# Transformer block: gated linear attention, block attention, cross-attention, routed experts

A Trainium2 kernel in Tile, and a series of changes to it. Each change is traced through the code, then its result is given.

The kernel runs one block on 512 tokens of width 1024, as four tiles of 128 rows. Most projections split fp32 operands into a rounded `F32R` high part and a remainder and sum three TensorE products in PSUM; ScalarE and VectorE evacuate the banks, GpSimd does some elementwise work, and the sync queue issues most loads. Large tiles come from `bp` (48 slots), medium ones from `mp` (13), and PSUM tiles from `pp` (8 slots of one bank each). Generators such as `project` and `c_bcast` are advanced between other steps to set the code order, and the framework derives the semaphores from each tile's reads and writes in that order. In the routing part, `c_route` picks two experts per token, `c_code` gives each a slot code, and `c_gather` collects expert inputs by one-hot matmuls accumulated in `g0`.

## The inputs

The reference program's inputs, by name, type and shape:

~~~text
x: float32 [1, 512, 1024]
mem: float32 [1, 256, 1024]
g_mem: float32 [1024]
rel_bias: float32 [32, 8]
g_mix: float32 [1, 1024]
w_in: float32 [1, 1024, 5136]
w_alpha_up: float32 [1, 16, 256]
b_alpha: float32 [1, 256]
g_gla_head: float32 [1, 4, 128]
w_proj_gla: float32 [1, 512, 1024]
w_proj_moba: float32 [1, 512, 1024]
w_out: float32 [1, 1024, 1024]
g_cross: float32 [1, 1024]
w_cq: float32 [1, 1024, 512]
w_ckv: float32 [1, 1024, 1024]
w_co: float32 [1, 512, 1024]
g_moe: float32 [1, 1024]
w_router_group: float32 [1, 1024, 4]
b_router_group: float32 [1, 4]
w_router_expert: float32 [1, 1024, 32]
b_router_expert: float32 [1, 32]
w_exp_gate: float32 [1, 32, 1024, 512]
w_exp_up: float32 [1, 32, 1024, 512]
w_exp_down: float32 [1, 32, 512, 1024]
g_final: float32 [1024]
~~~

## The kernel

This version passes the check below. Parts that the changes do not touch are left out, as marked.

~~~python
import math
from contextlib import ExitStack
from itertools import islice
import numpy as np
import concourse.bass as bass
import concourse.tile as tile
from concourse import mybir
from concourse._compat import with_exitstack
F32 = mybir.dt.float32
F32R = mybir.dt.float32r
BF16 = mybir.dt.bfloat16
I16 = mybir.dt.int16
I32 = mybir.dt.int32
U8 = mybir.dt.uint8
U32 = mybir.dt.uint32
AF = mybir.ActivationFunctionType
ALU = mybir.AluOpType
AX = mybir.AxisListType
P = 128
T = 512
NT = T // P
D = 1024
KD = D // P
NE = 32
CAP = 64
ESTR = 512
NX = (2 * T) // CAP
MASKED = -1.0e30
LOWEST = -3.0e38
EPS = 1e-6
def _t5_buckets():
    n = np.arange(256)
    nf = np.maximum(n, 1).astype(np.float32)
    large = 16 + (np.log(nf / np.float32(16)) / np.float32(math.log(8.0)) * np.float32(16)).astype(np.int32)
    large = np.minimum(large, 31)
    return np.where(n < 16, n, large)
def _shape_constants():
# ... lines 38 to 43 left out
    keep = np.concatenate(
        [np.eye(P, dtype=np.float32), np.tile(row, (P, 1)), (ESTR * (p // CAP) + p % CAP).astype(np.float32)[:, None]], axis=1
# ... lines 46 to 53 left out
C_KEEP, C_EARLY = _shape_constants()
def bcast_rows(ap, n):
    return bass.AP(tensor=ap.tensor, offset=ap.offset, ap=[[0, P], [1, n]])
@with_exitstack
def block_kernel(ctx, tc, x, mem, g_mem, rel_bias, g_mix, w_in, w_alpha_up, b_alpha, g_gla_head, w_proj_gla,
# ... lines 59 to 62 left out
    V, S, G, PE, SY = nc.vector, nc.scalar, nc.gpsimd, nc.tensor, nc.sync
# ... lines 64 to 67 left out
    cp = ctx.enter_context(tc.tile_pool(name="cp", bufs=1))
    bp = ctx.enter_context(tc.tile_pool(name="bp", bufs=NB))
    mp = ctx.enter_context(tc.tile_pool(name="mp", bufs=MB))
    sp = ctx.enter_context(tc.tile_pool(name="sp", bufs=4))
    pp = ctx.enter_context(tc.tile_pool(name="pp", bufs=8, space=bass.MemoryType.PSUM))
    dp = ctx.enter_context(tc.tile_pool(name="dp", bufs=1, space=bass.MemoryType.DRAM))
    ctx.enter_context(tc.manual_schedule(engines=MANUAL))
    def blk(name, shape, dt=F32):
        return bp.tile([P] + list(shape), dt, tag="b", name=name)
    def med(name, shape, dt=F32, parts=P):
        return mp.tile([parts] + list(shape), dt, tag="m", name=name)
    def small(name, shape, dt=F32):
        few = math.prod(shape) <= 8
        return sp.tile([P] + list(shape), dt, tag="few" if few else f"s_{name}", name=name, bufs=NS if few else 1)
    def ps(name, shape, parts=P):
        return pp.tile([parts] + list(shape), F32, tag="p", name=name)
    def cut(b):
        at = [0]
        def take(shape, dt=F32):
            size = math.prod(shape) * mybir.dt.size(dt) // 4
            o, at[0] = at[0], at[0] + size
            ap = b[:, o:at[0]]
            if dt != F32:
                ap = ap.bitcast(dt)
            return ap.rearrange("p (a b) -> p a b", b=shape[-1]) if len(shape) > 1 else ap
        return take
    def rows2(name, n, w=T, dt=F32):
        per = 1024 // w
        b = [blk(f"{name}{i}", [per, w], dt) for i in range(-(-n // per))]
        return [b[k // per][:, k % per, :] for k in range(n)]
    def hilo(name, n=KD, w=T):
        return rows2(name + "h", n, w, F32R), rows2(name + "l", n, w, F32R)
    def f(ap):
        return ap.bitcast(F32)
    def mm3(o, lh, ll, rh, rl, first, last):
        PE.matmul(o, lh, rh, start=first, stop=False)
        PE.matmul(o, lh, rl, start=False, stop=False)
        PE.matmul(o, ll, rh, start=False, stop=last)
    def mm(o, l, r, first=True, last=True, **kw):
        PE.matmul(o, l, r, start=first, stop=last, **kw)
    def tcol(t):
        return slice(t * P, (t + 1) * P)
    marks = set()
    def weave(main, fill):
        for req in main:
            if isinstance(req, str):
# ... lines 114 to 121 left out
    def drain(*gens):
        for g in gens:
            for _ in g:
                pass
    def steps(g, n):
        for _ in range(n):
            next(g, None)
    plan, loaded, ready, used = [], [], [], [0]
    def wview(w):
        return w.rearrange("(k p) n -> p k n", p=P)
    def add_feat(w, c0, nt):
        for i in range(nt):
            plan.append((wview(w)[:, :, c0 + i * P:c0 + (i + 1) * P], KD, P))
    def add_rows(w, c0, n, kparts=(4, 4)):
        kk = 0
        for kn in kparts:
            plan.append((wview(w)[:, kk:kk + kn, c0:c0 + n], kn, n))
            kk += kn
# ... lines 140 to 157 left out
    for c in range(2):
        for q in range(2):
            plan.append((wview(w_co)[:, 2 * q:2 * q + 2, 512 * c:512 * c + 512], 2, 512))
    def split(hi, lo, src, eng=V):
        S.activation(hi, src, AF.Copy)
        eng.tensor_tensor(lo, src, f(hi), op=ALU.subtract)
    def wload(n):
        while len(loaded) < min(n, len(plan)):
            src, k, w = plan[len(loaded)]
            raw = blk("wraw", [k, w])
            SY.dma_start(raw, src)
            loaded.append(raw)
    def wsplit(n, eng=V):
        wload(n)
        while len(ready) < min(n, len(plan)):
            _, k, w = plan[len(ready)]
            hi, lo = blk("whi", [k, w], F32R), blk("wlo", [k, w], F32R)
            split(hi, lo, loaded[len(ready)], eng)
            ready.append((hi, lo))
    def wnext(k, n):
        i = used[0]
        assert plan[i][1:] == (k, n), (i, plan[i][1:], k, n)
        used[0] += 1
        wload(i + 1 + AHEAD)
        wsplit(i + 1 + SAHEAD)
        return ready[i]
    keep = cp.tile([P, C_KEEP.shape[1]], F32, name="keep")
    x_in = [blk(f"xi{t}", [D]) for t in range(NT)]
    g_row = bp.tile([1, D], F32, tag="b", name="g_row")
# ... lines 187 to 211 left out
    neghalf = cp.tile([P, 4], F32, name="neghalf")
    ones_c = cp.tile([P, 1], BF16, name="ones_c")
# ... lines 214 to 221 left out
    def keep_warm(n):
        o = ps("warm", [P])
        for _ in range(n):
            mm(o, ones_b, ones_b)
# ... lines 226 to 246 left out
    def norm_rows(rows, gain):
        return scaled_rows(rows, rms_scale(rows), gain)
    def scaled_rows(rows, r, gain):
        xr = blk("xr", [D])
        V.scalar_tensor_tensor(xr, rows, r, gain, op0=ALU.mult, op1=ALU.mult)
        return xr
    class Feat:
        def __init__(self, name, n=KD, w=T):
            self.per = 1024 // w
            self.hb = [blk(f"{name}h{i}", [self.per, w], F32R) for i in range(n // self.per)]
            self.lb = [blk(f"{name}l{i}", [self.per, w], F32R) for i in range(n // self.per)]
            self.hi = [self.hb[k // self.per][:, k % self.per, :] for k in range(n)]
            self.lo = [self.lb[k // self.per][:, k % self.per, :] for k in range(n)]
        def put(self, k0, cols, src):
            parts = [((k0 + j) // self.per, src[:, j:j + self.per, :]) for j in range(0, src.shape[1], self.per)]
            for b, part in parts:
                S.activation(self.hb[b][:, :, cols], part, AF.Copy)
            for b, part in parts:
                V.tensor_tensor(self.lb[b][:, :, cols], part, f(self.hb[b][:, :, cols]), op=ALU.subtract)
    def to_feat(xr, dst, t, between=lambda: None):
        for h in range(2):
            if h:
                between()
            t_ps = ps("tps", [4, P])
            for j in range(4):
                PE.transpose(t_ps[:, j, :], xr[:, (4 * h + j) * P:(4 * h + j + 1) * P], ident)
            dst.put(4 * h, tcol(t), t_ps)
    def feat(o, wh, wl, xh, xl, us=0.65):
        nk = len(xh)
        for k in range(nk):
            mm3(o, wh[:, k, :], wl[:, k, :], xh[k], xl[k], k == 0, k == nk - 1)
            yield us
    def in_feat(n, evac, src, mark=None, w=T):
        for i in range(n):
            wh, wl = wnext(KD, P)
            o = ps("fo", [w])
            yield from feat(o, wh, wl, src.hi, src.lo, 0.65 * w / T)
            evac(i, o)
        marks.add(mark)
    def in_rows(evac, src, nt=NT, mark=None):
        acc = [ps(f"ro{t}", [512]) for t in range(nt)]
        kk = 0
        for kn in WIDE:
            wh, wl = wnext(kn, 512)
            for t in range(nt):
                for k in range(kk, kk + kn):
                    mm3(acc[t], src.hi[k][:, tcol(t)], src.lo[k][:, tcol(t)], wh[:, k - kk, :], wl[:, k - kk, :], k == 0,
                        k == KD - 1)
                    yield 0.65
                if kk + kn == KD:
                    evac(t, acc[t])
            kk += kn
        marks.add(mark)
# ... lines 300 to 318 left out
    r1 = []
    def between():
        r1.append(rms_scale(x_in[1]))
        wsplit(2)
# ... lines 323 to 360 left out
    tbd = dp.tile([8, P, 384], F32, name="tbd")
    tbias = []
    def load_bias():
        SY.dma_start(tbd, tb.rearrange("h (a u) -> h a u", a=1).to_broadcast([8, P, 384]))
        tbias.extend(rows2("tbias", 8, 256))
        tap = tbd[:, :, :]
        for h in range(8):
            SY.dma_start(tbias[h], bass.AP(tensor=tap.tensor, offset=tap.offset + 127 + P * 384 * h,
                                           ap=[[383, P], [1, 256]]))
# ... lines 370 to 396 left out
    def project():
        yield from in_feat(2, lambda i, o: S.activation(qk[2 + i], o, AF.Copy), hT)
        yield from in_feat(2, lambda i, o: S.activation(qk[i], o, AF.Copy, scale=0.125), hT, mark="qk")
        yield from in_rows(lambda t, o: S.activation(vg[t], o, AF.Copy), hT, mark="v")
        yield from in_feat(4, keys, hT)
        yield from in_feat(4, queries, hT)
        vm.extend(rows2("vm", NT))
        yield from in_rows(lambda t, o: S.activation(vm[t], o, AF.Copy), hT)
    gla_out = []
    def gla():
        at_ps = ps("at_ps", [T], parts=16)
        for t in range(NT):
            PE.transpose(at_ps[:, tcol(t)], alr[:, t, :], ident)
        alrT = med("alrT", [T], parts=17)
        G.memset(alrT, 1.0)
        V.tensor_copy(alrT[0:16, :], at_ps)
        ghb = med("ghb", [512])
        SY.dma_start(ghb, bcast_rows(g_gla_head, 512))
        yield 2.0
        loga = blk("loga", [NT, 256])
        zz, ab = [], []
        for i in range(2):
            z_ps = ps("z_ps", [2, 256])
            for j in range(2):
                mm(z_ps[:, j, :], alrT[:, tcol(2 * i + j)], wup)
            zz.append(z_ps.rearrange("p a b -> p (a b)"))
            ab.append(med("tmp", [512]))
            S.activation(ab[i], zz[i], AF.Abs)
        for i in range(2):
            S.activation(ab[i], ab[i], AF.Exp, scale=-1.0)
        for i in range(2):
            S.activation(ab[i], ab[i], AF.Ln, bias=1.0)
            V.scalar_tensor_tensor(loga[:, 2 * i:2 * i + 2, :].rearrange("p a b -> p (a b)"), zz[i], 0.0, ab[i],
                                   op0=ALU.min, op1=ALU.subtract)
        att = [blk(f"att{i}", [2, NT, P]) for i in range(2)]
        for i in range(2):
            G.memset(att[i], 0.0)
        yield "qk"
        q3, k4s, decs, st = [None] * 2, [None] * 2, [None] * 2, [None] * 2
        def c3(ap):
            return ap.rearrange("p (c t) -> p c t", t=64)
        for hp in range(2):
            b_ps = ps("b_ps", [T])
            for t in range(NT):
                mm(b_ps[:, tcol(t)], loga[:, t, tcol(hp)], tri)
            b_sb, dm, q1, k2 = rows2(f"gw{hp}", 4)
            q3[hp] = med("q3", [512])
            k4s[hp] = k4 = med("k4", [512])
            S.activation(b_sb, b_ps, AF.Copy, scale=1.0 / 16.0)
            bv = c3(b_sb)
            V.tensor_tensor(c3(dm), bv, bv[:, :, 31:32].to_broadcast([P, 8, 64]), op=ALU.subtract)
            S.activation(q1, dm, AF.Exp)
            S.activation(k2, dm, AF.Exp, scale=-1.0)
            V.tensor_tensor(q1, qk[hp], q1, op=ALU.mult)
            V.tensor_tensor(k2, qk[2 + hp], k2, op=ALU.mult)
            V.tensor_tensor(c3(dm), bv[:, :, 63:64].to_broadcast([P, 8, 64]), bv, op=ALU.subtract)
            S.activation(k4, dm, AF.Exp)
            V.tensor_tensor(k4, qk[2 + hp], k4, op=ALU.mult)
            decs[hp] = dec = small("dec", [8])
            S.activation(dec, bv[:, :, 63], AF.Exp)
            S.activation(q3[hp], b_sb, AF.Exp)
            V.tensor_tensor(q3[hp], qk[hp], q3[hp], op=ALU.mult)
            yield 6.0
            for half in range(2):
                sl = slice(64 * half, 64 * half + 64)
                a_ps = ps("a_ps", [NT, P])
                for t in range(NT):
                    mm(a_ps[:, t, :], k2[sl, tcol(t)], q1[sl, tcol(t)])
                V.copy_predicated(att[hp][:, half], gmask, a_ps)
            yield 1.0
            kr_ps = ps("kr_ps", [NT, P])
            for t in range(NT):
                PE.transpose(kr_ps[:, t, :], k4[:, tcol(t)], ident)
            kr = med("kr", [NT, P])
            V.tensor_copy(kr, kr_ps)
            yield GF[hp]
            yield "v"
            st[hp] = blk(f"st{hp}", [8, P])
            kv_ps = [ps(f"kv{i}", [4, P]) for i in range(2)]
            for c in range(7):
                rs = slice(64 * (c % 2), 64 * (c % 2) + 64)
                for half in range(2):
                    h = 2 * hp + half
                    mm(kv_ps[c % 2][64 * half:64 * half + 64, c // 2, :], kr[rs, c // 2, 64 * half:64 * half + 64],
                       vg[c // 2][rs, tcol(h)], skip_group_check=True)
            for c in range(7):
                kv = kv_ps[c % 2][:, c // 2, :]
                if c == 0:
                    V.tensor_copy(st[hp][:, 1, :], kv)
                else:
                    V.scalar_tensor_tensor(st[hp][:, c + 1, :], st[hp][:, c, :], dec[:, c:c + 1], kv, op0=ALU.mult,
                                           op1=ALU.add)
            yield 2.0
        for t in range(NT):
            G.tensor_tensor(rg[t], rg[t], ghb, op=ALU.mult)
        def finish(t, ot):
            t_ps = ps("ogt", [4, P])
            for h in range(4):
                PE.transpose(t_ps[:, h, :], ot[:, h, :], ident)
            og.put(0, tcol(t), t_ps)
        og = Feat("og", 4)
        gla_out.append(og)
        prev = None
        for t in range(NT):
            o_ps = [ps(f"o_ps{half}", [2, P]) for half in range(2)]
            sq = med("tmp", [4, P])
            for half in range(2):
                sl = slice(64 * half, 64 * half + 64)
                for hp in range(2):
                    h = 2 * hp + half
                    o = o_ps[half][:, hp, :]
                    mm(o, att[hp][:, half, t, :], vg[t][:, tcol(h)], True, False, skip_group_check=True)
                    for c in (2 * t, 2 * t + 1):
                        if c:
                            rs = slice(64 * (c % 2), 64 * (c % 2) + 64)
                            mm(o[rs], q3[hp][sl, c * 64:(c + 1) * 64], st[hp][sl, c, :], False, c == 2 * t + 1,
                               skip_group_check=True)
                S.activation(sq[:, half:4:2, :], o_ps[half], AF.Square)
            ss = small("ss4", [4])
            V.tensor_reduce(ss, sq, axis=AX.X, op=ALU.add)
            V.tensor_scalar(ss, ss, 1.0 / 128, EPS, op0=ALU.mult, op1=ALU.add)
            rr = small("rr4", [4])
            G.tensor_tensor(rr, ss, neghalf, op=ALU.pow)
            ot = med("ot", [4, P])
            for h in range(4):
                V.scalar_tensor_tensor(ot[:, h, :], o_ps[h % 2][:, h // 2, :], rr[:, h:h + 1], rg[t][:, tcol(h)],
                                       op0=ALU.mult, op1=ALU.mult)
            yield 2.5
            if prev:
# ... lines 526 to 528 left out
        finish(*prev)
    fill = project()
    weave(gla(), fill)
    load_bias()
    drain(fill)
    og = gla_out[0]
    om = Feat("om", 4)
    zg, zm = [], []
    def gates():
        for z in (zg, zm):
            z.extend(rows2("z", 8))
            yield from in_feat(8, lambda i, o: S.activation(z[i], o, AF.Copy), hT)
    def moba():
        def scores(hp, i):
            L = (i + 1) * P
            far = max(i - 1, 0) * P
            res = []
            for half in range(2):
                h = 2 * hp + half
                s_ps = ps("s_ps", [max(L, 256)])
                for part in range(2):
                    mm(s_ps, qmT[h][:, tcol(i)], kmT[h][part][:, 0:max(L, 256)], part == 0, part == 1)
                s_ps = s_ps[:, 0:L]
                pr = med("pr", [512])
                mx = small("mx", [2])
                if far:
# ... lines 555 to 567 left out
        def normalise(i, res):
            for pr, sm in res:
                if i > 1:
                    V.tensor_tensor(sm[:, 0:1], sm[:, 0:1], sm[:, 1:2], op=ALU.add)
                ri = small("ri", [1])
                V.reciprocal(ri, sm[:, 0:1])
                V.tensor_scalar(pr[:, 0:(i + 1) * P], pr[:, 0:(i + 1) * P], ri, None, op0=ALU.mult)
# ... lines 575 to 644 left out
    def out_half(c):
        wos = [wnext(2, 512) for q in range(4)]
        def part(o, t, ks):
            for k in ks:
                mm3(o, mT.hi[k][:, tcol(t)], mT.lo[k][:, tcol(t)], wos[k // 2][0][:, k % 2, :],
                    wos[k // 2][1][:, k % 2, :], k == 0, k == KD - 1)
        early = 2 if c == 0 else 0
# ... lines 652 to 654 left out
        for t in range(NT):
            if t < early:
                part(o[t], t, [KD - 1])
            else:
                o.append(ps("xo", [512]))
                part(o[t], t, range(KD))
            xs = x_sb[t][:, 512 * c:512 * c + 512]
            V.tensor_tensor(xs, o[t], xs, op=ALU.add)
            yield t
    drain(out_half(0))
# ... lines 665 to 668 left out
    for t in out_half(1):
        rows[t] = norm_rows(x_sb[t], gcr)
        if t:
            to_feat(rows[t - 1], hc, t - 1)
    kc = [blk(f"kc{q}", [4, 256], F32R) for q in range(2)]
    fill = in_feat(4, lambda h, o: split(kc[0][:, h, :], kc[1][:, h, :], o), mn, w=256)
    for _ in range(16):
        next(fill)
    to_feat(rows[NT - 1], hc, NT - 1)
    drain(fill)
    qc = hilo("qc", 4)
    def queries(h, o):
        split(qc[0][h], qc[1][h], o)
        if h == 1:
            S.activation(small("warm", [1]), neghalf[:, 0:1], AF.Exp)
        wsplit(used[0] + QW[h])
    drain(in_feat(4, queries, hc))
    wr = route([KD, 40])
    G.memset(wr[:, :, 4:8], 0.0)
    SY.dma_start(wr[:, :, 0:4], w_router_group[0].rearrange("(k p) n -> p k n", p=P))
    SY.dma_start(wr[:, :, 8:40], w_router_expert[0].rearrange("(k p) n -> p k n", p=P))
    rbias = route([40])
    G.memset(rbias[:, 4:8], LOWEST)
    SY.dma_start(rbias[:, 0:4], bcast_rows(b_router_group, 4))
    SY.dma_start(rbias[:, 8:40], bcast_rows(b_router_expert, 32))
    gmo = med("gmo", [P])[0:8, :]
    SY.dma_start(gmo, g_moe[0].rearrange("(k p) -> k p", p=P))
    gps = ps("gps", [8])
    PE.transpose(gps, gmo, ident[0:8, 0:8])
    gcol = cp.tile([P, KD], F32, name="gcol")
    V.tensor_copy(gcol, gps)
    gmo2 = med("gmo2", [256])[0:4, :]
    SY.dma_start(gmo2, g_moe[0].rearrange("(q p) -> q p", p=256))
    gps2 = ps("gps2", [2, 4])
    for j in range(2):
        PE.transpose(gps2[:, j, :], gmo2[:, j:256:2], ident[0:4, 0:4])
    gfeat = cp.tile([P, KD], F32, name="gfeat")
    V.tensor_copy(gfeat.rearrange("p (q j) -> p j q", j=2), gps2)
    V.tensor_tensor(wr, wr, gcol.rearrange("p (k a) -> p k a", a=1).to_broadcast([P, KD, 40]), op=ALU.mult)
    SC = 1.0 / math.sqrt(128.0)
    vc = blk("vc", [2, 512])
    xrh = [blk(f"xrh{t}", [D], F32R) for t in range(NT)]
    xrl = [blk(f"xrl{t}", [D], F32R) for t in range(NT)]
    lg = route([NT, 40])
    pr_c, pt_c, oc, wco, r2, hx, sc_c, ssq, x2o = {}, {}, {}, [], {}, {}, {}, {}, {}
    def c_scores(t):
        sc_c[t] = [ps("cs_ps", [2, 256]) for hh in range(2)]
        for h in range(4):
            mm3(sc_c[t][h // 2][:, h % 2, :], qc[0][h][:, tcol(t)], qc[1][h][:, tcol(t)], kc[0][:, h, :], kc[1][:, h, :],
                True, True)
    def c_exp(t):
        pr_c[t] = []
        for s_ps in sc_c.pop(t):
            nm = small("nm2", [2])
            V.tensor_reduce(nm, s_ps, axis=AX.X, op=ALU.max)
            V.tensor_scalar(nm, nm, -SC, None, op0=ALU.mult)
            pr = med("prc", [2, 256])
            sm = small("sm2", [2])
            for a in range(2):
# ... lines 728 to 730 left out
    def c_normalise(t):
        for pr, sm in pr_c[t]:
            ri = small("ri2", [2])
            V.reciprocal(ri, sm)
            for a in range(2):
                V.tensor_scalar(pr[:, a, :], pr[:, a, :], ri[:, a:a + 1], None, op0=ALU.mult)
    def c_transpose(t):
        pt_c[t] = ptc = blk("ptc", [4, 2, P])
        for hh, (pr, _) in enumerate(pr_c.pop(t)):
            t_ps = ps("ptc_ps", [4, P])
            for a in range(2):
                for j in range(2):
                    PE.transpose(t_ps[:, 2 * a + j, :], pr[:, a, tcol(j)], ident)
            S.activation(ptc[:, 2 * hh:2 * hh + 2].rearrange("p a j q -> p (a j) q"), t_ps, AF.Copy)
    def c_values(t):
        ptc = pt_c.pop(t)
        o_ps = ps("co_ps", [4, P])
        for h in range(4):
            for j in range(2):
                mm(o_ps[:, h, :], vc[:, j, tcol(h)], ptc[:, h, j, :], j == 0, j == 1)
        oc[t] = med("och", [4, P], F32R), med("ocl", [4, P], F32R)
        split(*oc[t], o_ps)
    def c_out(t, c):
        if c == 0:
            hx[t] = blk("hx", [KD, P])
            ssq[t] = small("ss2", [2])
        och, ocl = oc[t]
        o = ps("x2o", [512])
        for k in range(4):
            w = wco[2 * c + k // 2]
            mm(o, och[:, k, :], w[0][:, k % 2, :], k == 0, False)
            mm(o, och[:, k, :], w[1][:, k % 2, :], False, False)
        for k in range(4):
            mm(o, ocl[:, k, :], wco[2 * c + k // 2][0][:, k % 2, :], False, k == 3)
        x2o[t, c] = o
    def c_residual(t, c):
        xs = x_sb[t][:, 512 * c:512 * c + 512]
        V.tensor_tensor(xs, x2o.pop((t, c)), xs, op=ALU.add)
        junk = med("sqj", [512])
        S.activation(junk, xs, AF.Square, scale=1.0 / math.sqrt(D), accum_out=ssq[t][:, c:c + 1])
    def c_feat(t, h):
        t_ps = ps("hx_ps", [4, P])
        for j in range(4):
            PE.transpose(t_ps[:, j, :], x_sb[t][:, (4 * h + j) * P:(4 * h + j + 1) * P], ident)
        S.activation(hx[t][:, 4 * h:4 * h + 4, :], t_ps, AF.Copy)
    def c_logits(t):
        l_ps = ps("l_ps", [40])
        for k in range(KD):
            mm(l_ps, hx[t][:, k, :], wr[:, k, :], k == 0, k == KD - 1)
        V.scalar_tensor_tensor(lg[:, t, :], l_ps, r2[t], rbias, op0=ALU.mult, op1=ALU.add)
    def c_scale(t):
        ms = small("ms", [1])
        V.scalar_tensor_tensor(ms, ssq[t][:, 0:1], EPS, ssq[t][:, 1:2], op0=ALU.add, op1=ALU.add)
        r2[t] = small("rr", [1])
        G.tensor_tensor(r2[t], ms, neghalf[:, 0:1], op=ALU.pow)
    def paired(x):
        return x.rearrange("a (q p j) -> a q j p", p=P, j=2)
    def c_high(t):
        S.activation(xrh[t].rearrange("a (q j p) -> a q j p", p=P, j=2), paired(x_sb[t]), AF.Copy, scale=r2[t])
    def c_low(t):
        for q in range(KD // 2):
            h = slice(2 * q * P, 2 * (q + 1) * P)
            lo, hi = (x[t][:, h].rearrange("a (j p) -> a j p", j=2) for x in (xrl, xrh))
            V.scalar_tensor_tensor(lo, x_sb[t][:, h].rearrange("a (p j) -> a j p", j=2), r2[t], f(hi), op0=ALU.mult,
                                   op1=ALU.subtract)
    def load_gate_up(e, to=None):
        for i, (q, w) in enumerate((q, w) for q in range(4) for w in (w_exp_gate, w_exp_up)):
            b = to[i % len(to)] if to else blk("we", [2, 512])
            SY.dma_start(b, wexp(w, e, 2 * q, 2 * q + 2))
            yield b
    def load_down(e, to=None):
        for q in range(4):
            b = to[q % len(to)].rearrange("p k n -> p (k n)") if to else blk("we", [D])
            SY.dma_start(b.rearrange("p (k n) -> p k n", k=1), wexp(w_exp_down, e, q, q + 1))
            yield b
    def load_down_halves(e):
        for c in range(2):
            for q in range(2):
                b = blk("we", [2, 512])
                rows = w_exp_down[0][e][2 * q * P:(2 * q + 2) * P, 512 * c:512 * c + 512]
                SY.dma_start(b, rows.rearrange("(k p) n -> p k n", p=P))
                yield b
# ... lines 813 to 825 left out
    def eload(n):
        while eloads[0] < min(n, elimit[0]):
            next(pair_loads)
            eloads[0] += 1
    def wexp(w, e, k0, k1):
        rows = w[0][e] if isinstance(e, int) else w[0][e].rearrange("a k n -> (a k) n")
        return rows[k0 * P:k1 * P, :].rearrange("(p k) n -> p k n", p=P)
    def rt(name, shape, dt=F32):
        return cp.tile([P] + list(shape), dt, name="rt_" + name)
    def bc(ap, shape):
        return ap.to_broadcast([P] + shape)
    gl = lg[:, :, 0:4]
    top = [route([NT, 8]) for i in range(3)]
    gm, m1, m2 = (m[:, :, 0:1] for m in top)
    OH = [route([NT, NE]) for i in range(2)]
    OHb = rt("OHb", [NT, NE], BF16)
    code = rt("code", [NT, 2])
    def first_max(i, vals, t):
        V.max(top[i][:, t, :], vals)
        at = small("at", [8], U32)
        V.max_index(at, top[i][:, t, :], vals)
        pos = small("pos", [1])
        V.tensor_copy(pos, at[:, 0:1])
        return pos
    def c_route(t):
        g = first_max(0, lg[:, t, 0:8], t)
        pen = small("pen", [4, 1])
        V.tensor_scalar(pen[:, :, 0], e32[:, 0:4], g, MASKED, op0=ALU.not_equal, op1=ALU.mult)
        el = small("el", [NE])
        V.tensor_tensor(el.rearrange("p (g j) -> p g j", g=4), lg[:, t, 8:40].rearrange("p (g j) -> p g j", g=4),
                        bc(pen, [4, 8]), op=ALU.add)
        V.tensor_scalar(OH[0][:, t, :], e32, first_max(1, el, t), None, op0=ALU.is_equal)
        el2 = small("el2", [NE])
        V.scalar_tensor_tensor(el2, OH[0][:, t, :], MASKED, el, op0=ALU.mult, op1=ALU.add)
        V.tensor_scalar(OH[1][:, t, :], e32, first_max(2, el2, t), None, op0=ALU.is_equal)
        V.tensor_tensor(OHb[:, t, :], OH[0][:, t, :], OH[1][:, t, :], op=ALU.add)
    def c_code(t):
        rk_ps = ps("rk_ps", [NE])
        mm(rk_ps, ones_b, e4, True, False)
        for s in range(t):
            mm(rk_ps, ones_b, OHb[:, s, :], False, False)
        mm(rk_ps, upper, OHb[:, t, :], False, True)
        for i in range(2):
            junk = small("rkj", [NE])
            V.tensor_tensor_reduce(out=junk, in0=rk_ps, in1=OH[i][:, t, :], scale=1.0, scalar=0.0, op0=ALU.mult,
                                   op1=ALU.add, accum_out=code[:, t, i:i + 1])
    def tile_hots(oh, rel, t, ns, a=None):
        a = med("oha", [ns]) if a is None else a
        V.tensor_scalar(a, jc[:, 0:ns], rel[:, t, 0:1], None, op0=ALU.is_equal)
        V.scalar_tensor_tensor(oh[:, t, :], jc[:, 0:ns], rel[:, t, 1:2], a, op0=ALU.is_equal, op1=ALU.add)
    def c_gather_part(t, kk, q):
        for a in range(2):
            mm(g0[kk][:, a, :], (xrh, xrl)[q][t][:, tcol(2 * kk + a)], oh[:, t, :], t == 0 and a == 0 and q == 0,
               t == NT - 1 and q == 1, skip_group_check=True)
    def c_gather(t, kks=range(KD // 2)):
        for kk in kks:
            if t == 0:
                g0[kk] = ps("g_ps", [2, 4 * CAP])
            for q in range(2):
                if not (t == NT - 1 and q == 0):
                    c_gather_part(t, kk, q)
            if t == NT - 1:
                k = 2 * kk
                S.activation(xT[k], g0[kk][:, 0, :], AF.Copy, scale=gfeat[:, k:k + 1])
                V.tensor_scalar(xT[k + 1], g0[kk][:, 1, :], gfeat[:, k + 1:k + 2], None, op0=ALU.mult)
    ge, gs, ex, den = (route([NT, n]) for n in (4, 1, 1, 1))
    wts = rt("wts", [NT, 2])
    sid = rt("sid", [NE])
    cw = []
    def c_weights():
        V.tensor_tensor(ge, gl, bc(gm, [NT, 4]), op=ALU.subtract)
        V.tensor_tensor(ex, m2, m1, op=ALU.subtract)
        S.activation(ge, ge, AF.Exp)
        S.activation(ex, ex, AF.Exp)
        V.tensor_reduce(gs, ge, axis=AX.X, op=ALU.add)
        V.scalar_tensor_tensor(den, ex, 1.0, gs, op0=ALU.add, op1=ALU.mult)
        V.reciprocal(wts[:, :, 0:1], den)
        V.tensor_tensor(wts[:, :, 1:2], wts[:, :, 0:1], ex, op=ALU.mult)
        V.tensor_scalar(sid, e512, pslot, None, op0=ALU.add)
    def c_bcast():
        cw.extend((med("codes", [2, T], I16), blk("wts", [2, T])))
        for q, src in enumerate((code, wts)):
            for i in range(2):
                b_ps = ps("cb_ps", [T])
                for t in range(NT):
                    PE.transpose(b_ps[:, tcol(t)], bc(src[:, t, i:i + 1], [P]), ident)
                S.activation(cw[q][:, i, :], b_ps, AF.Copy)
                yield
    g0, oh = {}, blk("oh", [NT, 4 * CAP], F32R)
    xT = rows2("xT", KD, 4 * CAP)
    vgen = in_rows(lambda t, o: S.activation(vc[:, t, :], o, AF.Copy), mn, nt=2)
    c_scores(0)
    c_exp(0)
    c_scores(1)
    c_exp(1)
    steps(vgen, 8)
    c_normalise(0)
    c_normalise(1)
    drain(vgen)
    wco.extend(wnext(2, 512) for _ in range(2))
    eload(PRE[0])
    c_transpose(0)
    c_scores(2)
    c_transpose(1)
    c_values(0)
    wco.extend(wnext(2, 512) for _ in range(2))
    c_scores(3)
    c_exp(2)
    for t in range(NT):
        c_out(t, 0)
        if t:
            c_route(t - 1)
        else:
            c_normalise(2)
        c_residual(t, 0)
        c_out(t, 1)
        c_residual(t, 1)
        if t + 1 < NT:
            c_values(t + 1)
        else:
            eload(PRE[2])
            c_gather(0, [2, 3])
        if t:
            c_low(t - 1)
        c_scale(t)
        if t:
            c_code(t - 1)
            tile_hots(oh, code, t - 1, 4 * CAP)
        if t == NT - 1:
            c_gather(1, LATE[0])
        c_feat(t, 0)
        if t == NT - 1:
            c_gather(1, LATE[1])
        c_feat(t, 1)
        c_high(t)
        if t == 0:
            c_exp(3)
            c_normalise(3)
        if t + 2 < NT:
            c_transpose(t + 2)
        if t == 1:
            eload(PRE[1])
        if t == 2:
            c_gather(0, [0, 1])
        c_logits(t)
    c_route(NT - 1)
    c_gather(1, LATE[2])
    c_gather(2)
    c_code(NT - 1)
    tile_hots(oh, code, NT - 1, 4 * CAP)
    c_low(NT - 1)
    for kk in range(KD // 2):
        c_gather_part(NT - 1, kk, 0)
    bcast = c_bcast()
    steps(bcast, 2)
    c_weights()
    c_gather(NT - 1)
    S.activation(small("warm", [1]), neghalf[:, 0:1], AF.Silu)
    spilled = []
    def spill_list():
        ct_ps = ps("ct_ps", [NE])
        for t in range(NT):
            mm(ct_ps, ones_b, OHb[:, t, :], t == 0, t == NT - 1)
        extra = rt("extra", [NE])
        V.tensor_scalar(extra, ct_ps, float(CAP), None, op0=ALU.is_gt)
        for j in range(2, T // CAP):
            V.scalar_tensor_tensor(extra, ct_ps, float(CAP * j), extra, op0=ALU.is_gt, op1=ALU.add)
        yield
        cum = [rt(f"cum{i}", [NE]) for i in range(2)]
        V.tensor_copy(cum[0], extra)
        for j in range(5):
            src, dst, w = cum[j % 2], cum[(j + 1) % 2], 1 << j
            V.tensor_copy(dst[:, 0:w], src[:, 0:w])
            V.tensor_tensor(dst[:, w:NE], src[:, w:NE], src[:, 0:NE - w], op=ALU.add)
        cum = cum[1]
        yield
        le = med("le", [NX, NE])
        cum_b = bc(cum.rearrange("p (a n) -> p a n", a=1), [NX, NE])
        V.tensor_tensor(le, cum_b, bc(ix.rearrange("p (x a) -> p x a", a=1), [NX, NE]), op=ALU.is_le)
        xe = rt("xe", [NX])
        V.tensor_reduce(xe, le, axis=AX.X, op=ALU.add)
        yield
        V.tensor_tensor(le, cum_b, le, op=ALU.mult)
        xb = rt("xb", [NX])
        V.tensor_reduce(xb, le, axis=AX.X, op=ALU.max)
        yield
        V.tensor_tensor(xb, ix, xb, op=ALU.subtract)
        V.tensor_scalar(xb, xb, 1.0, float(CAP), op0=ALU.add, op1=ALU.mult)
        V.scalar_tensor_tensor(xb, xe, float(ESTR), xb, op0=ALU.mult, op1=ALU.add)
        xi = rt("xi", [1 + NX], I32)
        V.tensor_copy(xi[:, 0:1], cum[:, NE - 1:NE])
        V.tensor_scalar(xi[:, 1:1 + NX], xe, float(NE - 1), None, op0=ALU.min)
        spilled.extend((xi, xb))
    def group_hots(g):
        rel = small("rel", [NT, 2])
        V.tensor_scalar(rel, code, -float(4 * ESTR * g), None, op0=ALU.add)
        oh = blk("oh", [NT, 4 * CAP], F32R)
        for t in range(NT):
            tile_hots(oh, rel, t, 4 * CAP)
        return oh
    def gather(oh, xT, ns, to=None):
        for k in range(KD):
# ... lines 1028 to 1030 left out
            for t in range(NT):
                for q, src in enumerate((xrh, xrl)):
                    mm(o, src[t][:, tcol(k)], oh[:, t, :], t == 0 and q == 0, t == NT - 1 and q == 1)
            S.activation(xT[k], o, AF.Copy, scale=gfeat[:, k:k + 1])
            yield
    def slot_rows(codes, n=P, oa=None):
        ot, oa = med("ot", [T], F32R)[0:n], (med("oa", [T]) if oa is None else oa)[0:n]
        c0, c1 = (cw[0][0:n, i, :] for i in range(2))
        V.tensor_scalar(oa, c0, codes, None, op0=ALU.is_equal)
        V.scalar_tensor_tensor(ot, c1, codes, oa, op0=ALU.is_equal, op1=ALU.add)
        ws = small("ws", [2])[0:n]
        for i, c in enumerate((c0, c1)):
            V.scalar_tensor_tensor(oa, c, codes, cw[1][0:n, i, :], op0=ALU.is_equal, op1=ALU.mult,
                                   accum_out=ws[:, i:i + 1])
        V.tensor_tensor(ws[:, 0:1], ws[:, 0:1], ws[:, 1:2], op=ALU.add)
        return ot, ws
    def gate_up(gu, k, xk, ws):
        for q in range(2):
            for x, w, own in zip(xk, ws, halves):
                mm(gu[q][own], x, w[2 * (k // 2) + q][:, k % 2, :], k == 0, k == KD - 1, skip_group_check=True)
    def hidden(gu, ws, n=P, hid=None):
        hid = (med("hid", [4, P]) if hid is None else hid)[0:n]
        row = hid.rearrange("p a b -> p (a b)")
        S.activation(row, gu[0][0:n], AF.Silu)
        V.scalar_tensor_tensor(row, row, ws[:, 0:1], gu[1][0:n], op0=ALU.mult, op1=ALU.mult)
        return hid
    def hidden_t(hid, n=P, t_ps=None):
        t_ps = ps("ht_ps", [4, n]) if t_ps is None else t_ps
        for a in range(4):
            PE.transpose(t_ps[:, a, :], hid[:, a, :], ident[0:n, 0:n])
        hid_t = med("hid_t", [4, n])
        S.activation(hid_t, t_ps, AF.Copy)
        return hid_t
    def down(y_ps, hid_t, ft, ws, cs=(0, 1)):
        for c in cs:
            for i, (w, own) in enumerate(zip(ws, halves)):
                mm(y_ps[c][own], hid_t[:, ft, 64 * i:64 * i + 64], w[8 + ft][:, 512 * c:512 * c + 512], ft == 0,
                   ft == 3, skip_group_check=True)
    def rows_hilo(y, n=P, parts=None):
        parts = [a[0:n] for a in parts or (med("yh", [512], F32R), med("yl", [512], F32R))]
        split(*parts, y[0:n])
        return parts
    def product(o, ot, t, y, first=True):
        for i in range(2):
            mm(o, ot[:, tcol(t)], y[i], first and i == 0, i == 1)
# ... lines 1076 to 1114 left out
    NP = NE // 2
# ... lines 1116 to 1176 left out
    def x_part(i, t):
        a, n = ranges[i]
        return x_sb[t][:, a:a + n]
    def y_part(i):
        return y_ps[i][:, 0:ranges[i][1]]
    def last_down(i, fts):
        a, n = ranges[i]
        c, a = divmod(a, 512)
        for ft in fts:
            for e, (b, own) in enumerate(zip(w, halves)):
                mm(y_ps[i][own, 0:n], hid_t[:, ft, 64 * e:64 * e + 64], b[8 + 2 * c + ft // 2][:, ft % 2, a:a + n],
                   ft == 0, ft == 3, skip_group_check=True)
    y = [[med(q, [n], F32R) for q in ("yh", "yl")] for _, n in ranges]
    def high(i):
        S.activation(y[i][0], y_part(i), AF.Copy)
    def low(i):
        V.tensor_tensor(y[i][1], y_part(i), f(y[i][0]), op=ALU.subtract)
    def products(i):
        n = ranges[i][1]
        o = [ps("c_ps", [512 // n, n]) for _ in range(NT * n // 512)]
        o = [b[:, q, :] for b in o for q in range(512 // n)]
        for t in range(NT):
            product(o[t], ot, t, y[i])
        return o
    def add(o, i, t):
        V.tensor_tensor(x_part(i, t), o[t], x_part(i, t), op=ALU.add)
    def square(i, t):
        S.activation(blk("sqj", [512])[:, 0:ranges[i][1]], x_part(i, t), AF.Square, scale=1.0 / math.sqrt(D),
                     accum_out=ssq[t][:, i:i + 1])
    def gains(t):
        G.tensor_tensor(xo[t][:, 0:512], x_part(0, t), gf[:, 0:512], op=ALU.mult)
    def scale(t):
        ms = small("ms", [1])
        V.tensor_reduce(ms, ssq[t], axis=AX.X, op=ALU.add)
        G.tensor_tensor(r[t], ms, neghalf[:, 0:1], op=ALU.pow)
    def low_half(t):
        S.activation(xo[t][:, 0:512], xo[t][:, 0:512], AF.Copy, scale=r[t])
    def high_half(t):
        V.scalar_tensor_tensor(xo[t][:, 512:], x_sb[t][:, 512:], r[t], gf[:, 512:], op0=ALU.mult, op1=ALU.mult)
    last_down(0, range(4))
    high(0)
# ... lines 1218 to 1244 left out
            scale(2)
        low_half(t)
        high_half(t)
        if t == 0:
            scale(3)
        if t + 1 < NT:
            SY.dma_start(out[tcol(t), :], xo[t])
    S.dma_start(out[tcol(t), 0:512], xo[t][:, 0:512])
    SY.dma_start(out[tcol(t), 512:], xo[t][:, 512:])
WIDE = 2, 2, 2, 2
SPILL = 15, 2, 376
MEM_AT, WOS = (0, 1), {5: 4, 6: 4}
LATE = [], [], range(4)
BC_AT = 2
GF = (2.0, 8.0)
KDUP = "SV"
QW = (0, 3, 4, 4)
NB = 48
WARM = (14, 12)
DEPTH = 35, 33
OH_AT = 3
AHEAD, SAHEAD = 4, 2
FILL = (4, 3), (5, 3), (5, 4), (5, 4)
MANUAL = None
PRE = (8, 16, 16)
MB = 13
NS = 24
_INS = ['x', 'mem', 'g_mem', 'rel_bias', 'g_mix', 'w_in', 'w_alpha_up', 'b_alpha', 'g_gla_head', 'w_proj_gla',
        'w_proj_moba', 'w_out', 'g_cross', 'w_cq', 'w_ckv', 'w_co', 'g_moe', 'w_router_group', 'b_router_group',
        'w_router_expert', 'b_router_expert', 'w_exp_gate', 'w_exp_up', 'w_exp_down', 'g_final']
_OUTS = [((1, 512, 1024), 'float32')]
def kernel(**inputs):
    import concourse.bacc as _bacc
    import concourse.tile as _tile
    from concourse.bass_utils import run_bass_kernel_spmd as _run
    nc = _bacc.Bacc("TRN2", target_bir_lowering=False, num_devices=1, dynamic_dma_scratch_size=1024)
    arrays, args = {}, []
    named = [(name, np.ascontiguousarray(inputs[name])) for name in _INS]
    for name, a in named + [("c_keep", C_KEEP), ("c_early", C_EARLY)]:
        arrays[f"in_{name}_dram"] = a
        args.append(nc.dram_tensor(f"in_{name}_dram", a.shape, mybir.dt.from_np(a.dtype), kind="ExternalInput").ap())
    for i, (shape, dtype) in enumerate(_OUTS):
        dt = mybir.dt.from_np(np.dtype(dtype))
        args.append(nc.dram_tensor(f"out_{i}_dram", shape, dt, kind="ExternalOutput").ap())
# ... lines 1289 to 1293 left out
~~~

## The check

Each version is built for the chip and then run in the instruction-level simulator with its race detector on. The run must end, and the outputs must be finite and agree with the reference within bounds. A version can fail by a data race (a PSUM bank conflict among them), a semaphore race, a deadlock, NaN or inf, wrong values, a read of memory that it has not written, or a refusal by the build. The simulator fills memory that was never written with NaN and refuses most reads of bytes that still belong to an earlier tile. Tile gives a tile its slot at its first write; tiles of one tag take their slots in the order in which the code first writes them, while other ready work may be reordered; a deadlock over slots is found when the kernel is built.

## Change 1, to the kernel above

~~~diff
--- before.py
+++ after.py
@@ -500,17 +500,19 @@
         for t in range(NT):
             o_ps = [ps(f"o_ps{half}", [2, P]) for half in range(2)]
             sq = med("tmp", [4, P])
+            for hp in range(2):
+                for half in range(2):
+                    mm(o_ps[half][:, hp, :], att[hp][:, half, t, :], vg[t][:, tcol(2 * hp + half)], hp == 0, False,
+                       skip_group_check=True)
+            for hp in range(2):
+                for i in range(2):
+                    for half in range(2):
+                        c = 2 * t + (i + half) % 2
+                        sl, rs = (slice(64 * a, 64 * a + 64) for a in (half, c % 2))
+                        if c:
+                            mm(o_ps[half][rs, hp, :], q3[hp][sl, c * 64:(c + 1) * 64], st[hp][sl, c, :], False, True,
+                               skip_group_check=True)
             for half in range(2):
-                sl = slice(64 * half, 64 * half + 64)
-                for hp in range(2):
-                    h = 2 * hp + half
-                    o = o_ps[half][:, hp, :]
-                    mm(o, att[hp][:, half, t, :], vg[t][:, tcol(h)], True, False, skip_group_check=True)
-                    for c in (2 * t, 2 * t + 1):
-                        if c:
-                            rs = slice(64 * (c % 2), 64 * (c % 2) + 64)
-                            mm(o[rs], q3[hp][sl, c * 64:(c + 1) * 64], st[hp][sl, c, :], False, c == 2 * t + 1,
-                               skip_group_check=True)
                 S.activation(sq[:, half:4:2, :], o_ps[half], AF.Square)
             ss = small("ss4", [4])
             V.tensor_reduce(ss, sq, axis=AX.X, op=ALU.add)
@@ -705,6 +707,11 @@
     gfeat = cp.tile([P, KD], F32, name="gfeat")
     V.tensor_copy(gfeat.rearrange("p (q j) -> p j q", j=2), gps2)
     V.tensor_tensor(wr, wr, gcol.rearrange("p (k a) -> p k a", a=1).to_broadcast([P, KD, 40]), op=ALU.mult)
+    take = cut(med("lts", [512]))
+    lt, sel = [take([P]) for _ in range(2)], take([40])
+    for b in lt:
+        G.memset(b, 0.0)
+    V.tensor_tensor(sel, ident[:, 0:40], ident[:, 64:104], op=ALU.add)
     SC = 1.0 / math.sqrt(128.0)
     vc = blk("vc", [2, 512])
     xrh = [blk(f"xrh{t}", [D], F32R) for t in range(NT)]
@@ -774,9 +781,15 @@
             PE.transpose(t_ps[:, j, :], x_sb[t][:, (4 * h + j) * P:(4 * h + j + 1) * P], ident)
         S.activation(hx[t][:, 4 * h:4 * h + 4, :], t_ps, AF.Copy)
     def c_logits(t):
+        lt_ps = ps("lt_ps", [P])
+        for k in range(KD):
+            mm(lt_ps[64 * (k % 2):64 * (k % 2) + 40], wr[:, k, :], hx[t][:, k, :], k < 2, k >= KD - 2,
+               skip_group_check=True)
+        S.activation(lt[t % 2][0:40], lt_ps[0:40], AF.Copy)
+        V.tensor_copy(lt[t % 2][64:104], lt_ps[64:104])
+    def c_sum(t):
         l_ps = ps("l_ps", [40])
-        for k in range(KD):
-            mm(l_ps, hx[t][:, k, :], wr[:, k, :], k == 0, k == KD - 1)
+        mm(l_ps, lt[t % 2], sel)
         V.scalar_tensor_tensor(lg[:, t, :], l_ps, r2[t], rbias, op0=ALU.mult, op1=ALU.add)
     def c_scale(t):
         ms = small("ms", [1])
@@ -934,6 +947,7 @@
     for t in range(NT):
         c_out(t, 0)
         if t:
+            c_sum(t - 1)
             c_route(t - 1)
         else:
             c_normalise(2)
@@ -968,6 +982,8 @@
         if t == 2:
             c_gather(0, [0, 1])
         c_logits(t)
+    c_gather(1, [0])
+    c_sum(NT - 1)
     c_route(NT - 1)
     c_gather(1, LATE[2])
     c_gather(2)
@@ -1254,7 +1270,7 @@
 WIDE = 2, 2, 2, 2
 SPILL = 15, 2, 376
 MEM_AT, WOS = (0, 1), {5: 4, 6: 4}
-LATE = [], [], range(4)
+LATE = [], [], range(1, 4)
 BC_AT = 2
 GF = (2.0, 8.0)
 KDUP = "SV"
~~~

The change reorders the `o_ps` matmuls with one start per bank, and computes router logits transposed into two partition halves of `lt_ps`, which `c_sum` later adds through `sel`. Two things are to be checked: whether each `o_ps` region overwrites on its first matmul and accumulates afterwards, and whether `lt[t % 2]` holds tile `t`'s logits, with zeros in its other rows, when `c_sum` reads it.

`o_ps[half]` has a bank of its own. Its only start is the `hp == 0` matmul over all 128 partitions, which by the PSUM page of the Trainium skill clears the written bits of the whole bank. The `hp == 1` matmul therefore overwrites its columns, and every later matmul finds set bits and adds. For each `half` and `hp`, `c` passes both chunks of tile `t` once, and `if c:` drops only chunk 0.

Even `k` writes partitions 0 to 39 of `lt_ps`, odd `k` 64 to 103; these are different quadrants, so the two starts leave each other's bits alone. The copies fill rows 0:40 and 64:104 of `lt[t % 2]`, and the other rows keep the zeros of `G.memset`. `sel` has ones at rows `j` and `64 + j`, so `c_sum` adds both halves. `c_sum(t - 1)` stands before `c_logits(t)`, and the same buffer is next written by `c_logits(t + 1)`. `c_sum(NT - 1)` precedes `c_route(NT - 1)`.

Verdict: it passes the check.

Result: the version passed the check.

## Change 2, on top of change 1

~~~diff
--- before.py
+++ after.py
@@ -457,12 +457,13 @@
             S.activation(q3[hp], b_sb, AF.Exp)
             V.tensor_tensor(q3[hp], qk[hp], q3[hp], op=ALU.mult)
             yield 6.0
+            a_ps = [ps("a_ps", [NT, P]) for half in range(2)]
+            for t in range(NT):
+                for half in range(2):
+                    sl = slice(64 * half, 64 * half + 64)
+                    mm(a_ps[half][:, t, :], k2[sl, tcol(t)], q1[sl, tcol(t)])
             for half in range(2):
-                sl = slice(64 * half, 64 * half + 64)
-                a_ps = ps("a_ps", [NT, P])
-                for t in range(NT):
-                    mm(a_ps[:, t, :], k2[sl, tcol(t)], q1[sl, tcol(t)])
-                V.copy_predicated(att[hp][:, half], gmask, a_ps)
+                V.copy_predicated(att[hp][:, half], gmask, a_ps[half])
             yield 1.0
             kr_ps = ps("kr_ps", [NT, P])
             for t in range(NT):
@@ -707,11 +708,6 @@
     gfeat = cp.tile([P, KD], F32, name="gfeat")
     V.tensor_copy(gfeat.rearrange("p (q j) -> p j q", j=2), gps2)
     V.tensor_tensor(wr, wr, gcol.rearrange("p (k a) -> p k a", a=1).to_broadcast([P, KD, 40]), op=ALU.mult)
-    take = cut(med("lts", [512]))
-    lt, sel = [take([P]) for _ in range(2)], take([40])
-    for b in lt:
-        G.memset(b, 0.0)
-    V.tensor_tensor(sel, ident[:, 0:40], ident[:, 64:104], op=ALU.add)
     SC = 1.0 / math.sqrt(128.0)
     vc = blk("vc", [2, 512])
     xrh = [blk(f"xrh{t}", [D], F32R) for t in range(NT)]
@@ -781,15 +777,9 @@
             PE.transpose(t_ps[:, j, :], x_sb[t][:, (4 * h + j) * P:(4 * h + j + 1) * P], ident)
         S.activation(hx[t][:, 4 * h:4 * h + 4, :], t_ps, AF.Copy)
     def c_logits(t):
-        lt_ps = ps("lt_ps", [P])
+        l_ps = ps("l_ps", [40])
         for k in range(KD):
-            mm(lt_ps[64 * (k % 2):64 * (k % 2) + 40], wr[:, k, :], hx[t][:, k, :], k < 2, k >= KD - 2,
-               skip_group_check=True)
-        S.activation(lt[t % 2][0:40], lt_ps[0:40], AF.Copy)
-        V.tensor_copy(lt[t % 2][64:104], lt_ps[64:104])
-    def c_sum(t):
-        l_ps = ps("l_ps", [40])
-        mm(l_ps, lt[t % 2], sel)
+            mm(l_ps, hx[t][:, k, :], wr[:, k, :], k == 0, k == KD - 1)
         V.scalar_tensor_tensor(lg[:, t, :], l_ps, r2[t], rbias, op0=ALU.mult, op1=ALU.add)
     def c_scale(t):
         ms = small("ms", [1])
@@ -806,6 +796,13 @@
             lo, hi = (x[t][:, h].rearrange("a (j p) -> a j p", j=2) for x in (xrl, xrh))
             V.scalar_tensor_tensor(lo, x_sb[t][:, h].rearrange("a (p j) -> a j p", j=2), r2[t], f(hi), op0=ALU.mult,
                                    op1=ALU.subtract)
+    def c_low_last(t):
+        for c in range(2):
+            h = slice(512 * c, 512 * c + 512)
+            xs = med("xs", [512])
+            G.tensor_tensor(xs, x_sb[t][:, h], r2[t].to_broadcast([P, 512]), op=ALU.mult)
+            lo, hi = (x[t][:, h].rearrange("a (q j p) -> a q j p", p=P, j=2) for x in (xrl, xrh))
+            G.tensor_tensor(lo, paired(xs), f(hi), op=ALU.subtract)
     def load_gate_up(e, to=None):
         for i, (q, w) in enumerate((q, w) for q in range(4) for w in (w_exp_gate, w_exp_up)):
             b = to[i % len(to)] if to else blk("we", [2, 512])
@@ -872,12 +869,13 @@
         V.scalar_tensor_tensor(el2, OH[0][:, t, :], MASKED, el, op0=ALU.mult, op1=ALU.add)
         V.tensor_scalar(OH[1][:, t, :], e32, first_max(2, el2, t), None, op0=ALU.is_equal)
         V.tensor_tensor(OHb[:, t, :], OH[0][:, t, :], OH[1][:, t, :], op=ALU.add)
-    def c_code(t):
+    def c_code(t, fill=iter(())):
         rk_ps = ps("rk_ps", [NE])
         mm(rk_ps, ones_b, e4, True, False)
         for s in range(t):
             mm(rk_ps, ones_b, OHb[:, s, :], False, False)
         mm(rk_ps, upper, OHb[:, t, :], False, True)
+        next(fill, None)
         for i in range(2):
             junk = small("rkj", [NE])
             V.tensor_tensor_reduce(out=junk, in0=rk_ps, in1=OH[i][:, t, :], scale=1.0, scalar=0.0, op0=ALU.mult,
@@ -890,7 +888,7 @@
         for a in range(2):
             mm(g0[kk][:, a, :], (xrh, xrl)[q][t][:, tcol(2 * kk + a)], oh[:, t, :], t == 0 and a == 0 and q == 0,
                t == NT - 1 and q == 1, skip_group_check=True)
-    def c_gather(t, kks=range(KD // 2)):
+    def c_gather(t, kks=range(KD // 2), between=iter(())):
         for kk in kks:
             if t == 0:
                 g0[kk] = ps("g_ps", [2, 4 * CAP])
@@ -899,6 +897,8 @@
                     c_gather_part(t, kk, q)
             if t == NT - 1:
                 k = 2 * kk
+                if kk == KD // 2 - 1:
+                    steps(between, 2)
                 S.activation(xT[k], g0[kk][:, 0, :], AF.Copy, scale=gfeat[:, k:k + 1])
                 V.tensor_scalar(xT[k + 1], g0[kk][:, 1, :], gfeat[:, k + 1:k + 2], None, op0=ALU.mult)
     ge, gs, ex, den = (route([NT, n]) for n in (4, 1, 1, 1))
@@ -947,7 +947,6 @@
     for t in range(NT):
         c_out(t, 0)
         if t:
-            c_sum(t - 1)
             c_route(t - 1)
         else:
             c_normalise(2)
@@ -982,20 +981,17 @@
         if t == 2:
             c_gather(0, [0, 1])
         c_logits(t)
-    c_gather(1, [0])
-    c_sum(NT - 1)
+    c_low_last(NT - 1)
     c_route(NT - 1)
     c_gather(1, LATE[2])
     c_gather(2)
-    c_code(NT - 1)
+    bcast = c_bcast()
+    c_code(NT - 1, bcast)
     tile_hots(oh, code, NT - 1, 4 * CAP)
-    c_low(NT - 1)
     for kk in range(KD // 2):
         c_gather_part(NT - 1, kk, 0)
-    bcast = c_bcast()
-    steps(bcast, 2)
     c_weights()
-    c_gather(NT - 1)
+    c_gather(NT - 1, between=bcast)
     S.activation(small("warm", [1]), neghalf[:, 0:1], AF.Silu)
     spilled = []
     def spill_list():
@@ -1270,7 +1266,7 @@
 WIDE = 2, 2, 2, 2
 SPILL = 15, 2, 376
 MEM_AT, WOS = (0, 1), {5: 4, 6: 4}
-LATE = [], [], range(1, 4)
+LATE = [], [], range(4)
 BC_AT = 2
 GF = (2.0, 8.0)
 KDUP = "SV"
~~~

The change interleaves the `a_ps` halves, restores the direct `c_logits`, moves the last `xrl` subtraction to GpSimd, and starts `c_bcast` inside `c_code`, continuing it inside `c_gather`. Two things are to be checked: whether both `xs` tiles get `mp` slots and `xrl[NT - 1]` is complete before the gather reads it, and whether every `code` column is written before `c_bcast` transposes it.

Each `xs` is a `[512]` tile with one write and one read, both on GpSimd and adjacent in the code, so its slot comes free when the subtraction ends. The two passes cover columns 0:512 and 512:1024 of `xrl[NT - 1]`. Its reader, `c_gather_part` with `q` 1, stands inside the later `c_gather(NT - 1, between=bcast)`. That place holds.

`code[:, t, :]` gets its values from the `accum_out` in `c_code(t)`, and the loop has called that for `t` 0 to 2. In `c_code(NT - 1, bcast)` the line `next(fill, None)` stands before the `V.tensor_tensor_reduce` loop. The first step of `c_bcast` runs there with `src` as `code` and `i` 0, and its inner loop covers all four `t`.

The fourth `PE.transpose` thus reads `code[:, 3, 0:1]` ahead of its write, and code order makes that write wait for the read. Nothing has written these bytes of `code`, a tile of the single-buffer pool `cp`, so they still hold the fill value. Columns 384:512 of `cb_ps` become NaN.

Verdict: it produces NaN or inf.

Result: the version produced NaN or inf.

~~~text
NonfiniteError: cb_ps_4634 has 16384 nan elements, 25%
~~~

## Change 3, on top of change 1

~~~diff
--- before.py
+++ after.py
@@ -457,12 +457,13 @@
             S.activation(q3[hp], b_sb, AF.Exp)
             V.tensor_tensor(q3[hp], qk[hp], q3[hp], op=ALU.mult)
             yield 6.0
+            a_ps = [ps("a_ps", [NT, P]) for half in range(2)]
+            for t in range(NT):
+                for half in range(2):
+                    sl = slice(64 * half, 64 * half + 64)
+                    mm(a_ps[half][:, t, :], k2[sl, tcol(t)], q1[sl, tcol(t)])
             for half in range(2):
-                sl = slice(64 * half, 64 * half + 64)
-                a_ps = ps("a_ps", [NT, P])
-                for t in range(NT):
-                    mm(a_ps[:, t, :], k2[sl, tcol(t)], q1[sl, tcol(t)])
-                V.copy_predicated(att[hp][:, half], gmask, a_ps)
+                V.copy_predicated(att[hp][:, half], gmask, a_ps[half])
             yield 1.0
             kr_ps = ps("kr_ps", [NT, P])
             for t in range(NT):
@@ -781,7 +782,7 @@
             PE.transpose(t_ps[:, j, :], x_sb[t][:, (4 * h + j) * P:(4 * h + j + 1) * P], ident)
         S.activation(hx[t][:, 4 * h:4 * h + 4, :], t_ps, AF.Copy)
     def c_logits(t):
-        lt_ps = ps("lt_ps", [P])
+        lt_ps, l_ps = ps("lt_ps", [P]), ps("l_ps", [40])
         for k in range(KD):
             mm(lt_ps[64 * (k % 2):64 * (k % 2) + 40], wr[:, k, :], hx[t][:, k, :], k < 2, k >= KD - 2,
                skip_group_check=True)
~~~

The change allocates both `a_ps` tiles before alternating their matmuls between halves, and adds an `l_ps` tile call beside `lt_ps` in `c_logits`, while `c_sum` keeps its own. Two things are to be checked: whether two live `a_ps` tiles fit the eight `pp` slots alongside the other work, and whether the `l_ps` named in `c_logits` leaves the slot order of tag `p` satisfiable.

An `a_ps` tile is `[NT, P]` in fp32: 2 KiB, one bank, one of the eight slots of tag `p`. No `yield` stands between the first writes of the two, so `project` can add no tile there. `project` runs its parts one after another and holds open either one `fo` tile of `in_feat` or four `ro` accumulators of `in_rows`. `b_ps` has already been read into `b_sb`, and every earlier PSUM tile of `gla` has its last read above this point too. Four and two make six of eight. Everything that each `V.copy_predicated` needs stands above it. Each half contracts its own 64 rows into its own bank, and every matmul starts and stops, so nothing accumulates.

A slot is given at the first write. The `l_ps` named in `c_logits` is a local that the function neither writes nor reads, so it takes no slot and has no place in the order. `c_sum` makes its own tile, writes it with `mm(l_ps, lt[t % 2], sel)` and reads it in the next statement. The logits path keeps the first-write order of the version it starts from.

Verdict: it passes the check.

Result: the version passed the check.

## Change 4, on top of change 3

~~~diff
--- before.py
+++ after.py
@@ -708,11 +708,6 @@
     gfeat = cp.tile([P, KD], F32, name="gfeat")
     V.tensor_copy(gfeat.rearrange("p (q j) -> p j q", j=2), gps2)
     V.tensor_tensor(wr, wr, gcol.rearrange("p (k a) -> p k a", a=1).to_broadcast([P, KD, 40]), op=ALU.mult)
-    take = cut(med("lts", [512]))
-    lt, sel = [take([P]) for _ in range(2)], take([40])
-    for b in lt:
-        G.memset(b, 0.0)
-    V.tensor_tensor(sel, ident[:, 0:40], ident[:, 64:104], op=ALU.add)
     SC = 1.0 / math.sqrt(128.0)
     vc = blk("vc", [2, 512])
     xrh = [blk(f"xrh{t}", [D], F32R) for t in range(NT)]
@@ -782,15 +777,9 @@
             PE.transpose(t_ps[:, j, :], x_sb[t][:, (4 * h + j) * P:(4 * h + j + 1) * P], ident)
         S.activation(hx[t][:, 4 * h:4 * h + 4, :], t_ps, AF.Copy)
     def c_logits(t):
-        lt_ps, l_ps = ps("lt_ps", [P]), ps("l_ps", [40])
+        l_ps = ps("l_ps", [40])
         for k in range(KD):
-            mm(lt_ps[64 * (k % 2):64 * (k % 2) + 40], wr[:, k, :], hx[t][:, k, :], k < 2, k >= KD - 2,
-               skip_group_check=True)
-        S.activation(lt[t % 2][0:40], lt_ps[0:40], AF.Copy)
-        V.tensor_copy(lt[t % 2][64:104], lt_ps[64:104])
-    def c_sum(t):
-        l_ps = ps("l_ps", [40])
-        mm(l_ps, lt[t % 2], sel)
+            mm(l_ps, hx[t][:, k, :], wr[:, k, :], k == 0, k == KD - 1)
         V.scalar_tensor_tensor(lg[:, t, :], l_ps, r2[t], rbias, op0=ALU.mult, op1=ALU.add)
     def c_scale(t):
         ms = small("ms", [1])
@@ -807,6 +796,13 @@
             lo, hi = (x[t][:, h].rearrange("a (j p) -> a j p", j=2) for x in (xrl, xrh))
             V.scalar_tensor_tensor(lo, x_sb[t][:, h].rearrange("a (p j) -> a j p", j=2), r2[t], f(hi), op0=ALU.mult,
                                    op1=ALU.subtract)
+    def c_low_last(t):
+        for c in range(2):
+            h = slice(512 * c, 512 * c + 512)
+            xs = med("xs", [512])
+            G.tensor_tensor(xs, x_sb[t][:, h], r2[t].to_broadcast([P, 512]), op=ALU.mult)
+            lo, hi = (x[t][:, h].rearrange("a (q j p) -> a q j p", p=P, j=2) for x in (xrl, xrh))
+            G.tensor_tensor(lo, paired(xs), f(hi), op=ALU.subtract)
     def load_gate_up(e, to=None):
         for i, (q, w) in enumerate((q, w) for q in range(4) for w in (w_exp_gate, w_exp_up)):
             b = to[i % len(to)] if to else blk("we", [2, 512])
@@ -873,12 +869,13 @@
         V.scalar_tensor_tensor(el2, OH[0][:, t, :], MASKED, el, op0=ALU.mult, op1=ALU.add)
         V.tensor_scalar(OH[1][:, t, :], e32, first_max(2, el2, t), None, op0=ALU.is_equal)
         V.tensor_tensor(OHb[:, t, :], OH[0][:, t, :], OH[1][:, t, :], op=ALU.add)
-    def c_code(t):
+    def c_code(t, fill=iter(())):
         rk_ps = ps("rk_ps", [NE])
         mm(rk_ps, ones_b, e4, True, False)
         for s in range(t):
             mm(rk_ps, ones_b, OHb[:, s, :], False, False)
         mm(rk_ps, upper, OHb[:, t, :], False, True)
+        next(fill, None)
         for i in range(2):
             junk = small("rkj", [NE])
             V.tensor_tensor_reduce(out=junk, in0=rk_ps, in1=OH[i][:, t, :], scale=1.0, scalar=0.0, op0=ALU.mult,
@@ -891,7 +888,7 @@
         for a in range(2):
             mm(g0[kk][:, a, :], (xrh, xrl)[q][t][:, tcol(2 * kk + a)], oh[:, t, :], t == 0 and a == 0 and q == 0,
                t == NT - 1 and q == 1, skip_group_check=True)
-    def c_gather(t, kks=range(KD // 2)):
+    def c_gather(t, kks=range(KD // 2), between=iter(())):
         for kk in kks:
             if t == 0:
                 g0[kk] = ps("g_ps", [2, 4 * CAP])
@@ -900,6 +897,8 @@
                     c_gather_part(t, kk, q)
             if t == NT - 1:
                 k = 2 * kk
+                if kk == KD // 2 - 1:
+                    steps(between, 2)
                 S.activation(xT[k], g0[kk][:, 0, :], AF.Copy, scale=gfeat[:, k:k + 1])
                 V.tensor_scalar(xT[k + 1], g0[kk][:, 1, :], gfeat[:, k + 1:k + 2], None, op0=ALU.mult)
     ge, gs, ex, den = (route([NT, n]) for n in (4, 1, 1, 1))
@@ -918,13 +917,21 @@
         V.tensor_scalar(sid, e512, pslot, None, op0=ALU.add)
     def c_bcast():
         cw.extend((med("codes", [2, T], I16), blk("wts", [2, T])))
-        for q, src in enumerate((code, wts)):
-            for i in range(2):
-                b_ps = ps("cb_ps", [T])
-                for t in range(NT):
-                    PE.transpose(b_ps[:, tcol(t)], bc(src[:, t, i:i + 1], [P]), ident)
-                S.activation(cw[q][:, i, :], b_ps, AF.Copy)
-                yield
+        b_ps = [ps("cb_ps", [T]) for i in range(2)]
+        for ts in (range(NT - 1), range(NT - 1, NT)):
+            for t in ts:
+                for i in range(2):
+                    PE.transpose(b_ps[i][:, tcol(t)], bc(code[:, t, i:i + 1], [P]), ident)
+            yield
+        for i in range(2):
+            S.activation(cw[0][:, i, :], b_ps[i], AF.Copy)
+        yield
+        for i in range(2):
+            b_ps = ps("cb_ps", [T])
+            for t in range(NT):
+                PE.transpose(b_ps[:, tcol(t)], bc(wts[:, t, i:i + 1], [P]), ident)
+            S.activation(cw[1][:, i, :], b_ps, AF.Copy)
+            yield
     g0, oh = {}, blk("oh", [NT, 4 * CAP], F32R)
     xT = rows2("xT", KD, 4 * CAP)
     vgen = in_rows(lambda t, o: S.activation(vc[:, t, :], o, AF.Copy), mn, nt=2)
@@ -948,7 +955,6 @@
     for t in range(NT):
         c_out(t, 0)
         if t:
-            c_sum(t - 1)
             c_route(t - 1)
         else:
             c_normalise(2)
@@ -983,20 +989,17 @@
         if t == 2:
             c_gather(0, [0, 1])
         c_logits(t)
-    c_gather(1, [0])
-    c_sum(NT - 1)
+    c_low_last(NT - 1)
     c_route(NT - 1)
     c_gather(1, LATE[2])
     c_gather(2)
-    c_code(NT - 1)
+    bcast = c_bcast()
+    c_code(NT - 1, bcast)
     tile_hots(oh, code, NT - 1, 4 * CAP)
-    c_low(NT - 1)
     for kk in range(KD // 2):
         c_gather_part(NT - 1, kk, 0)
-    bcast = c_bcast()
-    steps(bcast, 2)
     c_weights()
-    c_gather(NT - 1)
+    c_gather(NT - 1, between=bcast)
     S.activation(small("warm", [1]), neghalf[:, 0:1], AF.Silu)
     spilled = []
     def spill_list():
@@ -1271,7 +1274,7 @@
 WIDE = 2, 2, 2, 2
 SPILL = 15, 2, 376
 MEM_AT, WOS = (0, 1), {5: 4, 6: 4}
-LATE = [], [], range(1, 4)
+LATE = [], [], range(4)
 BC_AT = 2
 GF = (2.0, 8.0)
 KDUP = "SV"
~~~

The change restores the direct `c_logits`, moves the last `xrl` subtraction to GpSimd through `xs`, and splits `c_bcast` into five steps, one run inside `c_code` and two inside the last `c_gather`. Two things are to be checked: whether each `code` column is written before its transpose into `b_ps`, and whether both `cb_ps` tiles fit `pp` beside `g0` and `rk_ps` until they are copied.

The first step of `c_bcast` transposes `code` for `range(NT - 1)`, tiles 0 to 2. Loop passes 1 to 3 called `c_code(0)` to `c_code(2)`, so these are written when `next(fill, None)` runs inside `c_code(NT - 1, bcast)`. The `V.tensor_tensor_reduce` lines below it then write tile 3. At `kk` 3 of the last `c_gather`, `steps(between, 2)` transposes tile 3 and copies both full `b_ps` tiles into `cw[0]`. Two steps remain, the `wts` ones, as in the version it starts from, and `c_weights()` stands before them.

`g0` holds four banks, `rk_ps` one and the two `cb_ps` tiles two: seven of eight. `l_ps` was read at the end of `c_logits`. Until the copies, `tile_hots`, `c_gather_part` and `c_weights` call no `ps`, and `c_gather` calls it only for `t == 0`, so no other tile of tag `p` asks for a slot. `c_low_last(NT - 1)` writes `xrl[NT - 1]` ahead of the matmuls that read it.

Verdict: it passes the check.

Result: the version passed the check.
